# A change to a kernel

A Trainium2 kernel in Tile. Each change is traced through the code before it is run; then its result is given, and at the end why.

## The inputs

From the reference program:

~~~python
D_MODEL = 2048
BATCH = 1
SEQ = 256
DEPTH = 1
HEAD_DIM = 128
N_ATTN_HEADS = 8
ATTN_WIDTH = N_ATTN_HEADS * HEAD_DIM
N_CONV_GROUPS = 8
CONV_CH = N_CONV_GROUPS * HEAD_DIM
MIX_WIDTH = ATTN_WIDTH + CONV_CH
IN_COLS = 3 * ATTN_WIDTH + 2 * CONV_CH
CONV_K = 31
MOBA_BLOCK = 256
MOBA_TOPK = 3
Q_CHUNK = 128
D_FF = -(-8 * D_MODEL // (3 * 256)) * 256
N_MOD = 6
RMS_EPS = 1e-6
LN_EPS = 1e-5
NEG_INF = -1e30
CHUNK = 64
N_META = 16
D_ATTN = D_MODEL // 2
ATTN_HEADS = D_ATTN // HEAD_DIM
POOL_WINDOWS = (2, 4, 8, 16)
N_POOL_GROUPS = len(POOL_WINDOWS)
D_POOL = D_MODEL // 2
POOL_GROUP_DIM = D_POOL // N_POOL_GROUPS
D_FF_2 = 11 * D_MODEL // 4
CONV_WIDTH = 3
Q_BLOCK = 128
EPS = 1e-6
SPLIT_SIZES = (D_ATTN, D_ATTN, D_ATTN, ATTN_HEADS, D_POOL, D_MODEL, D_MODEL)
SPLIT_IDX = tuple(int(i) for i in np.cumsum(SPLIT_SIZES)[:-1])
D_IN = sum(SPLIT_SIZES)
F_OFF = 3 * D_ATTN
_drawn_inputs = setup_inputs
def setup_inputs(seed=0):
    out = dict(first_inputs(seed))
    for name, value in second_inputs(seed + 1).items():
        if name != "x":
            out[name + "_2"] = value
    return out
def setup_inputs(seed=0):
    import zlib
    import numpy as np
    out = dict(_drawn_inputs(seed))
    spreads = {}
    factors = {'mix_pre_g': 7.378,
     'mix_post_g': 7.185,
     'conv_b': 4.908,
     'conv_ln_g': 7.377,
     'conv_ln_b': 8.0,
     'ffn_pre_g': 5.957,
     'ffn_post_g': 7.903,
     'mix_pre_g_2': 3.217,
     'mix_post_g_2': 11.642,
     'ffn_pre_g_2': 9.057,
     'ffn_conv_b_2': 21.383,
     'ffn_post_g_2': 65.15}
    for name, (base, spread) in spreads.items():
        noise = np.random.default_rng([zlib.crc32(name.encode()), seed]).standard_normal(out[name].shape)
        drawn = base * np.exp(spread * noise) if base else spread * noise
        out[name] = __import__('jax').numpy.asarray(drawn.astype(out[name].dtype))
    for name, factor in factors.items():
        out[name] = (out[name] * factor).astype(out[name].dtype)
    return out
~~~

## The kernel

This version passes the check below. Parts that the changes do not touch are left out, as marked.

~~~python
from contextlib import ExitStack
import concourse.bass as bass
import concourse.tile as tile
from concourse import mybir
from concourse._compat import with_exitstack
F32 = mybir.dt.float32
FR = mybir.dt.float32r
BF = mybir.dt.bfloat16
AF = mybir.ActivationFunctionType
ALU = mybir.AluOpType
AX = mybir.AxisListType
D = 2048
KT = D // 128
S = 256
H = 8
HD = 128
CK = 31
DFF = 5632
FT = DFF // 128
NM = 16
L2 = NM + S
SCALE = HD ** -0.5
RMS_EPS = 1e-6
LN_EPS = 1e-5
NEG = -1e30
KO1 = 6
KO2 = 6
QKB = 3.6
WOB = 2.9
THIRDS = ((0, 4), (4, 8), (8, 11))
def _columns(spec):
    off, at = 0, {}
    for name, n in spec:
        at[name] = slice(off, off + n)
        off += n
    return at, off
C1, NC1 = _columns((
    ("ident", 128), ("ada_b", 96), ("mix_pre", 16), ("mix_post", 16),
))
C2, NC2 = _columns((
    ("mask", L2), ("conv_w", 8 * CK), ("conv_b", 8), ("ln_g", 8), ("ln_b", 8),
    ("ffn_pre", 16), ("ffn_post", 16),
    ("mix_pre_2", 16), ("mix_post_2", 16), ("ffn_pre_2", 16),
    ("bq", 8), ("bk", 8), ("bv", 8), ("bu", 8), ("bga", 16), ("bgp", 16), ("bf", 1),
    ("pool_scale", 8), ("conv_w_2", 3 * 88), ("conv_b_2", 88), ("meta_last", 32), ("meta_mask", NM),
))
@with_exitstack
def tile_two_blocks(ctx: ExitStack, tc: tile.TileContext, x, c, col1, col2, meta_t, ada, w_in_ko, w_in_t,
                    w_v, w_out_1, ffn_ko_1, ffn_half_1, ffn_up_1, ffn_dn_1, w_in_ko_2, w_f_2, w_in_t_2, pool_w_2,
                    w_gates_2, w_po_2, w_out_2, post_rows_2, ffn_ko_2, ffn_up_2, ffn_dn_2, out):
    nc = tc.nc
    cst = ctx.enter_context(tc.tile_pool(name="cst", bufs=1))
    slab = ctx.enter_context(tc.tile_pool(name="slab", bufs=1))
    wp = ctx.enter_context(tc.tile_pool(name="wp", bufs=4))
    tp = ctx.enter_context(tc.tile_pool(name="tp", bufs=4))
    sp = ctx.enter_context(tc.tile_pool(name="sp", bufs=4))
    ps = ctx.enter_context(tc.tile_pool(name="ps", bufs=1, space=bass.MemoryType.PSUM))
    V, A, PE = nc.vector, nc.scalar, nc.tensor
    def acc():
        return ps.tile([128, 512], F32, name="acc", tag="acc", bufs=6)
    def small_ps():
        return ps.tile([128, 512], F32, name="sps", tag="sps", bufs=2)
    def tmp():
        return tp.tile([128, 512], F32, name="tmp", tag="tmp")
    def col(n=2):
        return sp.tile([128, n], F32, name=f"col{n}", tag=f"col{n}")
    def take(tag):
        return slab.tile([128, 4352], F32, name=tag, tag=tag)
    def view(t, k, n, off=0):
        return t[:, off:off + k * n].rearrange("p (k n) -> p k n", n=n)
    def raw(src, n):
        t = wp.tile([128, 2048], F32, name="raw", tag="raw")
        nc.sync.dma_start(t[:, :n], src)
        return t
    def split(src, n):
        hi = wp.tile([128, 1024], FR, name="whi", tag="whi", bufs=3)
        lo = wp.tile([128, 1024], FR, name="wlo", tag="wlo", bufs=3)
        A.copy(hi[:, :n], src)
        V.tensor_sub(lo[:, :n], src, hi[:, :n].bitcast(F32))
        return hi, lo
    def split_act(hi, lo, src):
        A.copy(hi.bitcast(FR), src)
        V.tensor_sub(lo.bitcast(FR), src, hi)
    def mm3(o, wh, wl, xh, xl, start, stop):
        PE.matmul(o, lhsT=wh, rhs=xh, start=start, stop=False)
        PE.matmul(o, lhsT=wh, rhs=xl, start=False, stop=False)
        PE.matmul(o, lhsT=wl, rhs=xh, start=False, stop=stop)
    bgq, debt = [], [0.0]
    def later(cost, f):
        bgq.append((cost, f))
    def bg(us):
        debt[0] = min(debt[0] + us, us) if not bgq else debt[0] + us
        while bgq and debt[0] > 0:
            cost, f = bgq.pop(0)
            debt[0] -= cost
            f()
    def bg_all():
        while bgq:
            bgq.pop(0)[1]()
        debt[0] = 0.0
    def gemm_t(o, src, xh, xl, k0=0, nk=16):
        r = raw(src, nk * 128)
        for h in range(0, nk, 8):
            hi, lo = split(r[:, h * 128:(h + 8) * 128], 1024)
            for i in range(8):
                k = k0 + h + i
                s = slice(i * 128, i * 128 + 128)
                mm3(o, hi[:, s], lo[:, s], xh(k), xl(k), h + i == 0, h + i == nk - 1)
    def gemm_t32(o, src, x):
        r = raw(src, 2048)
        for k in range(KT):
            PE.matmul(o, lhsT=r[:, k * 128:k * 128 + 128], rhs=x[:, k], start=k == 0, stop=k == KT - 1)
    def gemm_n(o0, o1, src, xh, xl, ks, start, stop):
        r = raw(src, 2048)
        for h in range(2):
            hi, lo = split(r[:, h * 1024:(h + 1) * 1024], 1024)
            for i in range(2):
                k = ks[2 * h + i]
                s = slice(i * 512, i * 512 + 512)
                st = start and h + i == 0
                sp_ = stop and h == 1 and i == 1
                for t, o in ((0, o0), (1, o1)):
                    q = slice(t * 128, t * 128 + 128)
                    PE.matmul(o, lhsT=xh(k)[:, q], rhs=hi[:, s], start=st, stop=False)
                    PE.matmul(o, lhsT=xh(k)[:, q], rhs=lo[:, s], start=False, stop=False)
                    PE.matmul(o, lhsT=xl(k)[:, q], rhs=hi[:, s], start=False, stop=sp_)
    k1 = cst.tile([128, NC1], F32, name="k1")
    k2 = cst.tile([128, NC2], F32, name="k2")
    X = cst.tile([128, 2, D], F32, name="X")
    cb = cst.tile([128, D], F32, name="cb")
    ones = cst.tile([128, 128], F32, name="ones")
    mean_c = cst.tile([128, 128], F32, name="mean_c")
    mhalf = cst.tile([128, 16], F32, name="mhalf")
    junk_v = cst.tile([128, 512], BF, name="junk_v")
    junk_a = cst.tile([128, 512], BF, name="junk_a")
    hm = cst.tile([128, KT, NM], F32, name="hm")
    crow = wp.tile([128, 2048], F32, name="raw", tag="raw")
    nc.sync.dma_start(crow[0:1], c)
    nc.sync.dma_start(k1, col1)
    for t in range(2):
        for h in range(2):
            nc.sync.dma_start(X[:, t, h * 1024:(h + 1) * 1024], x[t, :, h * 1024:(h + 1) * 1024])
    V.memset(ones, 1.0)
# ... lines 144 to 146 left out
    def kc(name):
        return k1[:, C1[name]] if name in C1 else k2[:, C2[name]]
    ada_b = kc("ada_b").rearrange("p (m k) -> p m k", k=16)
    def rsqrt(o, ss, n, eps):
        m = col(16)
        w = ss.shape[1]
        V.tensor_scalar(m[:, :w], ss, 1.0 / n, eps, op0=ALU.mult, op1=ALU.add)
        nc.gpsimd.tensor_tensor(o, m[:, :w], mhalf[:, :w], op=ALU.pow)
    def diag(rs):
        d = tp.tile([128, 2, 128], F32, name="diag", tag="diag", bufs=2)
        for t in range(2):
            V.tensor_scalar(d[:, t], ident, rs[:, t:t + 1], None, op0=ALU.mult)
        return d
    def sumsq_x(ss):
        for t in range(2):
            for q in range(4):
                A.activation(junk_a, X[:, t, q * 512:(q + 1) * 512], AF.Square, accum_out=ss[:, t, q:q + 1])
    def rstd_of(ss, n=D):
        s2, rs = col(2), col(2)
        V.tensor_reduce(s2, ss, axis=AX.X, op=ALU.add)
        rsqrt(rs, s2, n, RMS_EPS)
        return rs
    def ss_tile():
        return sp.tile([128, 2, 4], F32, name="ss4", tag="ss4")
    def norm_t(d, k):
        p = small_ps()
        for t in range(2):
            PE.matmul(p[:, t * 128:t * 128 + 128], lhsT=X[:, t, k * 128:k * 128 + 128], rhs=d[:, t],
                      start=True, stop=True)
        return p[:, :256]
    def ada_acc(m, k, o):
        r = raw(ada[m, k], 2048)
        for q in range(4):
            s = slice(q * 512, q * 512 + 512)
            V.scalar_tensor_tensor(junk_v, r[:, s], 1.0, cb[:, s], op0=ALU.mult, op1=ALU.mult,
                                   accum_out=o[:, q:q + 1])
    def scale_shift(msc, msh, gname, k, s):
        a = sp.tile([128, 2, 4], F32, name="ada4", tag="ada4")
        def end():
            ada_acc(msh, k, a[:, 1])
            r = col(2)
            V.tensor_reduce(r, a, axis=AX.X, op=ALU.add)
            V.tensor_add(s[:, 1:2], r[:, 1:2], ada_b[:, msh, k:k + 1])
            V.tensor_add(r[:, 0:1], r[:, 0:1], ada_b[:, msc, k:k + 1])
            V.scalar_tensor_tensor(s[:, 0:1], r[:, 0:1], 1.0, kc(gname)[:, k:k + 1], op0=ALU.add, op1=ALU.mult)
        return (lambda: ada_acc(msc, k, a[:, 0])), end
    def scsh():
        return sp.tile([128, 2], F32, name="scsh", tag="scsh", bufs=18)
    def gain_rows(G, m, post):
        ga = sp.tile([128, KT, 4], F32, name="gacc", tag="gacc", bufs=1)
        gc = sp.tile([128, KT], F32, name="gcol", tag="gcol", bufs=1)
        def one(k):
            ada_acc(m, k, ga[:, k])
        def chunk(q):
            s = slice(4 * q, 4 * q + 4)
            V.tensor_reduce(gc[:, s], ga[:, s], axis=AX.X, op=ALU.add)
            V.tensor_add(gc[:, s], gc[:, s], ada_b[:, m, s])
            V.tensor_mul(gc[:, s], gc[:, s], kc(post)[:, s])
            rows_from(G, gc, q)
        for q in range(4):
            for k in range(4 * q, 4 * q + 4):
                later(2.5, lambda k=k: one(k))
            later(1.2, lambda q=q: chunk(q))
    def rows_from(G, gc, q):
        d4 = tmp()
        for i in range(4):
            V.tensor_scalar(d4[:, i * 128:i * 128 + 128], ident, gc[:, 4 * q + i:4 * q + i + 1], None, op0=ALU.mult)
        p = small_ps()
        PE.matmul(p, lhsT=ones, rhs=d4, start=True, stop=True)
        A.copy(G[:, q * 512:(q + 1) * 512], p)
    def residual(yg, ssy):
        rs = rstd_of(ssy)
        ssx = ss_tile()
        for t in range(2):
            for q in range(4):
                s = slice(q * 512, q * 512 + 512)
                V.scalar_tensor_tensor(X[:, t, s], yg[:, t, s], rs[:, t:t + 1], X[:, t, s],
                                       op0=ALU.mult, op1=ALU.add)
                A.activation(junk_a, X[:, t, s], AF.Square, accum_out=ssx[:, t, q:q + 1])
        return ssx
    ssx = ss_tile()
    sumsq_x(ssx)
    for q in range(4):
        p = small_ps()
        PE.matmul(p, lhsT=ones[0:1, :], rhs=crow[0:1, q * 512:(q + 1) * 512], start=True, stop=True)
        A.activation(cb[:, q * 512:(q + 1) * 512], p, AF.Silu)
    dg = diag(rstd_of(ssx))
    HA, HB = take("HA"), take("HB")
    hh, hl = view(HA, KT, 256), view(HB, KT, 256)
    Cb = take("C")
    h32 = view(Cb, KT, 256)
    Bb = take("B")
    upad = view(Bb, 8, 286)
    V.memset(upad[:, :, 0:30], 0.0)
    Ab = take("A")
    cy = view(Ab, 8, 256)
    vt = view(Ab, 2, 1024, 2048)
    def hhf(k):
        return hh[:, k].bitcast(FR)
    def hlf(k):
        return hl[:, k].bitcast(FR)
    def h_tile(k, s, dgt):
        p = norm_t(dgt, k)
        V.tensor_scalar(h32[:, k], p, s[:, 0:1], s[:, 1:2], op0=ALU.mult, op1=ALU.add)
        split_act(hh[:, k], hl[:, k], h32[:, k])
    def glu(i, p):
        sg = tmp()
        A.activation(sg[:, :256], p[:, 256:], AF.Sigmoid)
        V.tensor_mul(upad[:, i, 30:], sg[:, :256], p[:, :256])
    cw = kc("conv_w").rearrange("p (i k) -> p i k", k=CK)
    def conv_taps(i, t0, t1):
        for t in range(t0, t1):
            u = upad[:, i, t:t + 256]
            if t == 0:
                V.tensor_scalar(cy[:, i], u, cw[:, i, 0:1], kc("conv_b")[:, i:i + 1], op0=ALU.mult, op1=ALU.add)
            else:
                V.scalar_tensor_tensor(cy[:, i], u, cw[:, i, t:t + 1], cy[:, i], op0=ALU.mult, op1=ALU.add)
    def conv_queue(i):
        for t0 in range(0, CK, 8):
            later(3.1, lambda t0=t0: conv_taps(i, t0, min(CK, t0 + 8)))
    accs = [acc() for _ in range(KO1)]
    for k in range(KT):
        s = scsh()
        for f in scale_shift(1, 0, "mix_pre", k, s):
            f()
        if k == 0:
            nc.sync.dma_start(k2, col2)
        h_tile(k, s, dg)
        w = raw(w_in_ko[k], 12 * 128)
        for i in range(KO1):
            for g in range(2):
                o = (2 * i + g) * 128
                PE.matmul(accs[i][:, g * 256:g * 256 + 256], lhsT=w[:, o:o + 128], rhs=h32[:, k],
                          start=k == 0 and g == 0, stop=k == KT - 1 and g == 1)
    for i in range(KO1):
        glu(i, accs[i])
        conv_queue(i)
    for i in range(KO1, 8):
        p = acc()
        for g in range(2):
            gemm_t32(p[:, g * 256:g * 256 + 256], w_in_t[2 * (i - KO1) + g], h32)
            bg(6.0)
        glu(i, p)
        conv_queue(i)
    for n in range(2):
        o = [acc(), acc()]
        for kq in range(4):
            w = raw(w_v[n, kq], 2048)
            for i in range(4):
                k = 4 * kq + i
                for t in range(2):
                    PE.matmul(o[t], lhsT=h32[:, k, t * 128:t * 128 + 128], rhs=w[:, i * 512:i * 512 + 512],
                              start=k == 0, stop=k == KT - 1)
            bg(6.5)
        for t in range(2):
            A.copy(vt[:, t, n * 512:n * 512 + 512], o[t])
    mh, ml = {}, {}
    def mix_slabs():
        mh[0], ml[0] = view(take("C"), KT, 256), view(take("D"), KT, 256)
    def ln_mean():
        p = small_ps()
        for i in range(8):
            PE.matmul(p[:, :256], lhsT=mean_c, rhs=cy[:, i], start=i == 0, stop=i == 7)
        for i in range(8):
            V.tensor_sub(cy[:, i], cy[:, i], p[:, :256])
    def ln_rest():
        p = small_ps()
        for i in range(8):
            sq = tmp()
            A.activation(sq[:, :256], cy[:, i], AF.Square)
            for t in range(2):
                PE.matmul(p[:, t:t + 1], lhsT=sq[:, t * 128:t * 128 + 128], rhs=ones[:, 0:1],
                          start=i == 0 and t == 0, stop=i == 7 and t == 1)
        rs = col(2)
        rsqrt(rs, p[:, 0:2], 1024, LN_EPS)
        d = diag(rs)
        pb = small_ps()
        PE.matmul(pb[:, :256], lhsT=ones, rhs=d, start=True, stop=True)
        rb = tmp()
        A.copy(rb[:, :256], pb[:, :256])
        for i in range(8):
            t = tmp()
            V.tensor_mul(t[:, :256], cy[:, i], rb[:, :256])
            A.activation(t[:, 256:], t[:, :256], AF.Silu, scale=kc("ln_g")[:, i:i + 1], bias=kc("ln_b")[:, i:i + 1])
            split_act(mh[0][:, 8 + i], ml[0][:, 8 + i], t[:, 256:])
    mix_slabs()
    later(3.0, ln_mean)
    later(6.0, ln_rest)
    sc2 = [scsh() for _ in range(KT)]
    have = []
    def sc2_queue(k):
        a, b = scale_shift(4, 3, "ffn_pre", k, sc2[k])
        later(2.6, a)
        later(2.6, b)
        later(0.0, lambda: have.append(k))
    for k in range(8):
        sc2_queue(k)
    mask = kc("mask")
    m1 = mask[:, 16:272]
    def softmax(s_ap, o_ap, msk, cq=None):
        n = s_ap.shape[0]
        if cq is None:
            V.scalar_tensor_tensor(o_ap, s_ap, SCALE, msk, op0=ALU.mult, op1=ALU.add)
        else:
            V.scalar_tensor_tensor(o_ap, s_ap, cq, msk, op0=ALU.add, op1=ALU.add)
        prob(o_ap, n)
    def prob(o_ap, n):
        mx, sm = col(1), col(1)
        mx, sm = mx[:n], sm[:n]
        V.tensor_reduce(mx, o_ap, axis=AX.X, op=ALU.max, negate=True)
        A.activation(o_ap, o_ap, AF.Exp, bias=mx, accum_out=sm)
        V.reciprocal(sm, sm)
        A.activation(o_ap, o_ap, AF.Copy, scale=sm)
    def attn_head(h, qt, kt):
        p = small_ps()
        PE.matmul(p[:, 0:128], lhsT=qt[:, 0:128], rhs=kt[:, 0:128], start=True, stop=True)
        PE.matmul(p[:, 128:384], lhsT=qt[:, 128:256], rhs=kt, start=True, stop=True)
        s = tmp()
        softmax(p[:, 0:128], s[:, 0:128], m1[:, 128:256])
        softmax(p[:, 128:384], s[:, 128:384], m1)
        pt = small_ps()
        for i in range(3):
            PE.transpose(pt[:, i * 128:i * 128 + 128], s[:, i * 128:i * 128 + 128], ident)
        pts = tmp()
        A.copy(pts[:, :384], pt[:, :384])
        po = small_ps()
        hs = slice(h * 128, h * 128 + 128)
        PE.matmul(po[:, 0:256], lhsT=vt[:, 0, hs], rhs=pts[:, 0:256], start=True, stop=False)
        PE.matmul(po[:, 128:256], lhsT=vt[:, 1, hs], rhs=pts[:, 256:384], start=False, stop=True)
        split_act(mh[0][:, h], ml[0][:, h], po[:, :256])
    qk = view(Bb, 8, 256, 8 * 286)
    for h in range(H):
        p = acc()
        j = 2 * (8 - KO1) + 2 * h
        for g in range(2):
            gemm_t(p[:, g * 256:g * 256 + 256], w_in_t[j + g], hhf, hlf)
            bg(QKB)
        qt, kt = qk[:, 2 * (h % 4)], qk[:, 2 * (h % 4) + 1]
        A.copy(qt, p[:, :256])
        A.copy(kt, p[:, 256:])
        attn_head(h, qt, kt)
    while len(bgq) > 24:
        bgq.pop(0)[1]()
    left, bgq[:] = bgq[:], []
    y = view(take("A"), 2, D)
    G = take("B")
    gain_rows(G, 2, "mix_post")
    bgq += left
    ssy = ss_tile()
    def mhf(k):
        return mh[0][:, k].bitcast(FR)
    def mlf(k):
        return ml[0][:, k].bitcast(FR)
    def y_out(y, G, o, t, n, ssy):
        s = slice(n * 512, n * 512 + 512)
        A.activation(junk_a, o, AF.Square, accum_out=ssy[:, t, n:n + 1])
        V.tensor_mul(y[:, t, s], o, G[:, s])
    for n in range(4):
        o = [acc(), acc()]
        order = (0, 2, 3, 1)
        for i, kq in enumerate(order):
            gemm_n(o[0], o[1], w_out_1[n, kq], mhf, mlf, range(4 * kq, 4 * kq + 4), i == 0, i == 3)
            bg(WOB)
        for t in range(2):
            y_out(y, G, o[t], t, n, ssy)
    def down(src, ah, al, y, k0, k1, base, first, last, G, ssy, us=0.0):
        for n in range(4):
            o = [acc(), acc()]
            for kq in range(k0, k1):
                gemm_n(o[0], o[1], src[n, kq], ah, al, range(4 * kq - base, 4 * kq - base + 4), kq == k0, kq == k1 - 1)
                bg(us)
            s = slice(n * 512, n * 512 + 512)
            for t in range(2):
                if first:
                    A.copy(y[:, t, s], o[t])
                elif not last:
                    V.tensor_add(y[:, t, s], y[:, t, s], o[t])
                else:
                    V.tensor_add(y[:, t, s], y[:, t, s], o[t])
                    A.activation(junk_a, y[:, t, s], AF.Square, accum_out=ssy[:, t, n:n + 1])
                    V.tensor_mul(y[:, t, s], y[:, t, s], G[:, s])
    dg = diag(rstd_of(residual(y, ssy)))
    HA, HB = take("HA"), take("HB")
    hh, hl = view(HA, KT, 256), view(HB, KT, 256)
    def ffn_h1(k):
        while k not in have:
            bgq.pop(0)[1]()
        p = norm_t(dg, k)
        t = tmp()
        V.tensor_scalar(t[:, :256], p, sc2[k][:, 0:1], sc2[k][:, 1:2], op0=ALU.mult, op1=ALU.add)
        split_act(hh[:, k], hl[:, k], t[:, :256])
    act = {}
    def actf(w):
        return lambda k: act[w][:, k].bitcast(FR)
    def swiglu(j, p, q=None):
        t = tmp()
        if q is not None:
            u = tmp()
            V.tensor_add(u, p, q)
            p = u
        A.activation(t[:, :256], p[:, :256], AF.Silu)
        V.tensor_mul(t[:, 256:], t[:, :256], p[:, 256:])
        split_act(act["h"][:, j], act["l"][:, j], t[:, 256:])
    def ahead(prod, ks, body, n=2):
        ks = list(ks)
        for k in ks[:n]:
            prod(k)
        for i, k in enumerate(ks):
            if i + n < len(ks):
                prod(ks[i + n])
            body(k)
    for k in range(8, KT):
        sc2_queue(k)
    part = [view(take(t), 8, 512) for t in ("A", "B")]
    act["h"], act["l"] = view(take("C"), 16, 256), view(take("D"), 16, 256)
    for half in range(2):
        ks = range(8 * half, 8 * half + 8)
        accs = [acc() for _ in range(KO1)]
        def body(k):
            r = raw(ffn_ko_1[k], 12 * 128)
            for h in range(2):
                hi, lo = split(r[:, h * 768:(h + 1) * 768], 768)
                for i in range(6):
                    g = i % 2
                    mm3(accs[3 * h + i // 2][:, g * 256:g * 256 + 256], hi[:, i * 128:i * 128 + 128],
                        lo[:, i * 128:i * 128 + 128], hhf(k), hlf(k), k == ks[0] and g == 0, k == ks[-1] and g == 1)
            if half == 0:
                bg(1.0)
        ahead(ffn_h1, ks, body)
        for j in range(16):
            if j < KO1:
                p = accs[j]
            else:
                p = acc()
                r = raw(ffn_half_1[half, j - KO1], 2048)
                for g in range(2):
                    hi, lo = split(r[:, g * 1024:(g + 1) * 1024], 1024)
                    for i, k in enumerate(ks):
                        mm3(p[:, g * 256:g * 256 + 256], hi[:, i * 128:i * 128 + 128], lo[:, i * 128:i * 128 + 128],
                            hhf(k), hlf(k), i == 0, i == 7)
                if half == 0:
                    bg(2.6)
            q = part[j // 8][:, j % 8]
            if half == 0:
                A.copy(q, p)
            else:
                swiglu(j, p, q)
    y = view(take("A"), 2, D)
    G = take("B")
    gain_rows(G, 5, "ffn_post")
    def meta():
        mt = tmp()
        nc.sync.dma_start(mt[:, :256], meta_t)
        sq = tmp()
        A.activation(sq[:, :256], mt[:, :256], AF.Square)
        p = small_ps()
# ... lines 503 to 506 left out
        for k in range(KT):
            V.scalar_tensor_tensor(hm[:, k], mt[:, k * 16:k * 16 + 16], kc("mix_pre_2")[:, k:k + 1], rs,
                                   op0=ALU.mult, op1=ALU.mult)
    later(8.0, meta)
    ssy = ss_tile()
    for ti, (k0, k1_) in enumerate(THIRDS):
        if ti:
            act["h"], act["l"] = view(take("C"), 16, 256), view(take("D"), 16, 256)
            for j in range(4 * k0, 4 * k1_):
                p = acc()
                for g in range(2):
                    gemm_t(p[:, g * 256:g * 256 + 256], ffn_up_1[j - 16, g], hhf, hlf)
                    bg(2.0)
                swiglu(j - 4 * k0, p)
        down(ffn_dn_1, actf("h"), actf("l"), y, k0, k1_, 4 * k0, ti == 0, ti == 2, G, ssy, 2.0)
    bg_all()
    dg = diag(rstd_of(residual(y, ssy)))
    HA, HB = take("HA"), take("HB")
    hh, hl = view(HA, KT, L2), view(HB, KT, L2)
# ... lines 526 to 528 left out
    def norm_split(k, p, g, hk, lk):
        A.activation(hk.bitcast(FR), p, AF.Copy, scale=g)
        V.scalar_tensor_tensor(lk.bitcast(FR), p, g, hk, op0=ALU.mult, op1=ALU.subtract)
    def from14(k):
        return hh[:, k, 14:].bitcast(FR)
    def from14l(k):
        return hl[:, k, 14:].bitcast(FR)
# ... lines 536 to 543 left out
    accs = [acc() for _ in range(KO2)]
    def body(k):
        r = raw(w_in_ko_2[k], 768)
        hi, lo = split(r[:, :768], 768)
        for i in range(KO2):
            mm3(accs[i][:, :L2], hi[:, i * 128:i * 128 + 128], lo[:, i * 128:i * 128 + 128], hhf(k), hlf(k),
                k == 0, k == KT - 1)
    ahead(lambda k: norm_split(k, norm_t(dg, k), gp2[:, k:k + 1], hh[:, k, 16:], hl[:, k, 16:]), range(KT), body)
    def u_out(i, p):
        A.activation(up2[(i // 2) % 2][:, i % 2, 16:], p[:, :L2], AF.Identity, bias=kc("bu")[:, i:i + 1])
# ... lines 554 to 571 left out
    rw = raw(pool_w_2, 2048)
    def pool_mm(g, hi, lo):
        dh, dl = dsplit[g % 2]
        for n in range(2):
            p = acc()
            for k in range(2):
                o = ((g % 2) * 2 + k) * 256 + n * 128
                mm3(p[:, :258], hi[:, o:o + 128], lo[:, o:o + 128], dh[:, k].bitcast(FR), dl[:, k].bitcast(FR),
                    k == 0, k == 1)
            i = 2 * g + n
            norm_split(i, p[:, :258], kc("pool_scale")[:, i:i + 1], plh[:, i], pll[:, i])
    fb = view(take("B"), 2, 528)[0:8]
    ncT = sp.tile([8, L2], F32, name="ncT", tag="ncT", bufs=1)
    nck = sp.tile([128, 2, 8], F32, name="nck", tag="nck", bufs=1)
# ... lines 586 to 622 left out
    Bb = take("B")
    vk = view(Bb, 2, 1024)
    vm = Bb[0:16, 2048:3072]
    def v_out(h, p):
        t = tmp()
        A.activation(t[:, :L2], p[:, :L2], AF.Identity, bias=kc("bv")[:, h:h + 1])
        q = small_ps()
        for i in range(2):
            PE.transpose(q[:, i * 128:i * 128 + 128], t[:, 16 + 128 * i:144 + 128 * i], ident)
        PE.transpose(q[0:16, 256:384], t[:, 0:16], ident)
        hs = slice(h * 128, h * 128 + 128)
        A.copy(vk[:, :, hs], q[:, 0:256].rearrange("p (t d) -> p t d", d=128))
        A.copy(vm[:, hs], q[0:16, 256:384])
# ... lines 636 to 645 left out
    bqs = sp.tile([128, 8], F32, name="bqs", tag="bqs", bufs=1)
# ... lines 647 to 671 left out
        hs = slice(h * 128, h * 128 + 128)
# ... lines 673 to 676 left out
    def attn_meta():
# ... lines 678 to 680 left out
        cd = sp.tile([8, 8, 2], F32, name="cd", tag="cd", bufs=1)
# ... lines 682 to 713 left out
    def plane(t):
        return lambda k: t[:, k].bitcast(FR)
# ... lines 716 to 718 left out
        ga = tmp()
# ... lines 720 to 733 left out
    G = take("HA")
    nc.sync.dma_start(G[:, :D], bass.AP(tensor=post_rows_2.tensor, offset=post_rows_2.offset, ap=[[0, 128], [1, D]]))
    y = view(take("D"), 2, D)
    ym = sp.tile([128, KT, 2], F32, name="ym", tag="ym", bufs=1)
# ... lines 738 to 752 left out
    def col_rms(src):
        sq = sp.tile([128, 2, KT], F32, name="sq2", tag="sq2", bufs=1)
        s2 = col(2)
        V.tensor_mul(sq, src.rearrange("p k t -> p t k"), src.rearrange("p k t -> p t k"))
        V.tensor_reduce(s2, sq, axis=AX.X, op=ALU.add)
        p = small_ps()
        PE.matmul(p[:, 0:2], lhsT=ones, rhs=s2, start=True, stop=True)
        rs = col(2)
        rsqrt(rs, p[:, 0:2], D, RMS_EPS)
        return rs.rearrange("p (o t) -> p o t", o=1).to_broadcast([128, KT, 2])
    def gcol(name):
        return kc(name).rearrange("p (k o) -> p k o", o=1).to_broadcast([128, KT, 2])
# ... lines 765 to 771 left out
    dg = diag(rstd_of(residual(y, ssy)))
    HA, HB = take("HA"), take("HB")
    hh, hl = view(HA, KT, 258), view(HB, KT, 258)
    split_act(hh[:, :, 0:2], hl[:, :, 0:2], ym)
    fp2 = kc("ffn_pre_2")
    cw2 = kc("conv_w_2").rearrange("p (j k) -> p j k", k=3)
    def conv3(o, p, j):
        A.activation(o, p[:, 0:256], AF.Identity, scale=cw2[:, j, 0:1], bias=kc("conv_b_2")[:, j:j + 1])
        V.scalar_tensor_tensor(o, p[:, 1:257], cw2[:, j, 1:2], o, op0=ALU.mult, op1=ALU.add)
        V.scalar_tensor_tensor(o, p[:, 2:258], cw2[:, j, 2:3], o, op0=ALU.mult, op1=ALU.add)
    def geglu(j, slot, pg, pv):
        t = tmp()
        conv3(t[:, :256], pg, j)
        A.activation(t[:, :256], t[:, :256], AF.Gelu_apprx_tanh)
        conv3(t[:, 256:], pv, FT + j)
        V.tensor_mul(t[:, 256:], t[:, 256:], t[:, :256])
        split_act(act["h"][:, slot], act["l"][:, slot], t[:, 256:])
    accs = [acc() for _ in range(KO2)]
    def body(k):
        r = raw(ffn_ko_2[k], 768)
        hi, lo = split(r[:, :768], 768)
        for i in range(KO2):
            mm3(accs[i][:, :258], hi[:, i * 128:i * 128 + 128], lo[:, i * 128:i * 128 + 128], hhf(k), hlf(k),
                k == 0, k == KT - 1)
    ahead(lambda k: norm_split(k, norm_t(dg, k), fp2[:, k:k + 1], hh[:, k, 2:], hl[:, k, 2:]), range(KT), body)
    y = view(take("C"), 2, D)
    G = take("D")
    nc.sync.dma_start(G[:, :D], bass.AP(tensor=post_rows_2.tensor, offset=post_rows_2.offset + D, ap=[[0, 128], [1, D]]))
    ssy = ss_tile()
    for ti, (k0, k1_) in enumerate(THIRDS):
        act["h"], act["l"] = view(take("A"), 16, 256), view(take("B"), 16, 256)
        for j in range(4 * k0, 4 * k1_):
            if j < KO2 // 2:
                pg, pv = accs[2 * j], accs[2 * j + 1]
            else:
                pg, pv = acc(), acc()
                gemm_t(pg[:, :258], ffn_up_2[j - KO2 // 2, 0], hhf, hlf)
                gemm_t(pv[:, :258], ffn_up_2[j - KO2 // 2, 1], hhf, hlf)
            geglu(j, j - 4 * k0, pg, pv)
        down(ffn_dn_2, actf("h"), actf("l"), y, k0, k1_, 4 * k0, ti == 0, ti == 2, G, ssy)
    rs = rstd_of(ssy)
    for t in range(2):
        for q in range(2):
            s = slice(q * 1024, q * 1024 + 1024)
            V.scalar_tensor_tensor(X[:, t, s], y[:, t, s], rs[:, t:t + 1], X[:, t, s], op0=ALU.mult, op1=ALU.add)
            nc.sync.dma_start(out[t, :, s], X[:, t, s])
def _stationary(w):
    k, n = w.shape
    return w.reshape(k // 128, 128, n // 128, 128).transpose(2, 1, 0, 3)
def _moving(w):
    k, n = w.shape
    return w.reshape(k // 512, 4, 128, n // 512, 512).transpose(3, 0, 2, 1, 4)
def _cols(v):
    return v.reshape(-1, 128).T
def _layout(a):
    import numpy as np
    def z(*shape):
        return np.zeros(shape, np.float32)
    o = {}
    o["x"] = a["x"].reshape(2, 128, D)
    o["c"] = a["c"].reshape(1, D)
    mask = np.where(np.arange(L2)[None, :] - 144 <= np.arange(128)[:, None], 0.0, NEG).astype(np.float32)
    b2 = a["b_in_2"][0]
    mm = z(128, NM)
# ... lines 836 to 838 left out
    vals = {
        "ident": np.eye(128, dtype=np.float32), "ada_b": _cols(a["ada_b"][0]),
        "mix_pre": _cols(a["mix_pre_g"][0]), "mix_post": _cols(a["mix_post_g"][0]),
        "mask": mask,
        "conv_w": a["conv_w"][0].reshape(CK, 8, 128).transpose(2, 1, 0).reshape(128, -1),
        "conv_b": _cols(a["conv_b"][0]), "ln_g": _cols(a["conv_ln_g"][0]), "ln_b": _cols(a["conv_ln_b"][0]),
        "ffn_pre": _cols(a["ffn_pre_g"][0]), "ffn_post": _cols(a["ffn_post_g"][0]),
# ... lines 846 to 849 left out
        "pool_scale": _cols(a["pool_scale_2"][0]),
        "conv_w_2": a["ffn_conv_w_2"][0].reshape(3, 88, 128).transpose(2, 1, 0).reshape(128, -1),
        "conv_b_2": _cols(a["ffn_conv_b_2"][0]),
        "meta_mask": mm,
        "meta_last": a["meta_tokens_2"][14:16].reshape(2, KT, 128).transpose(2, 1, 0).reshape(128, -1),
    }
    o["col1"] = np.concatenate([vals[n] for n in C1], axis=1)
    o["col2"] = np.concatenate([vals[n] for n in C2], axis=1)
    o["meta_t"] = a["meta_tokens_2"].reshape(NM, KT, 128).transpose(2, 1, 0).reshape(128, -1)
    o["ada"] = a["ada_w"][0].reshape(D, 6, KT, 128).transpose(1, 2, 3, 0)
    w = _stationary(a["w_in"][0])
    wq, wk, wa, wg = w[0:8], w[8:16], w[24:32], w[32:40]
    ag = np.stack([wa, wg], axis=1)
    o["w_in_ko"] = ag[:KO1].transpose(3, 2, 0, 1, 4).reshape(KT, 128, -1)
    qk = np.stack([wq, wk], axis=1)
    o["w_in_t"] = np.concatenate([ag[KO1:].reshape(-1, 128, D), qk.reshape(-1, 128, D)])
    o["w_v"] = _moving(a["w_in"][0][:, 2048:3072]).reshape(2, 4, 128, 2048)
    o["w_out_1"] = _moving(a["w_out"][0]).reshape(4, 4, 128, 2048)
    gu = np.stack([_stationary(a["w_gate"][0]), _stationary(a["w_up"][0])], axis=1)
    o["ffn_ko_1"] = gu[:KO1].transpose(3, 2, 0, 1, 4).reshape(KT, 128, -1)
    o["ffn_half_1"] = gu[KO1:16].reshape(16 - KO1, 2, 128, 2, 8, 128).transpose(3, 0, 2, 1, 4, 5).reshape(2, 16 - KO1, 128, 2048)
    o["ffn_up_1"] = gu[16:].reshape(FT - 16, 2, 128, 2048)
    o["ffn_dn_1"] = _moving(a["w_down"][0]).reshape(4, 11, 128, 2048)
    w2 = a["w_in_2"][0]
    u = _stationary(w2[:, 3080:4104])
    o["w_in_ko_2"] = u[:KO2].transpose(2, 1, 0, 3).reshape(KT, 128, -1)
    f = z(D, 128)
    f[:, :H] = w2[:, 3072:3080]
    o["w_f_2"] = _stationary(f).reshape(128, 2048)
    q, k, v = (_stationary(w2[:, i * 1024:(i + 1) * 1024]).reshape(8, 128, 2048) for i in range(3))
    o["w_in_t_2"] = np.concatenate([u[KO2:].reshape(-1, 128, 2048), v, np.stack([q, k], axis=1).reshape(16, 128, 2048)])
    o["pool_w_2"] = a["pool_w_2"][0].reshape(4, 2, 128, 256).transpose(2, 0, 1, 3).reshape(128, 2048)
    ga, gp = (_stationary(w2[:, i:i + D]).reshape(KT, 128, 2048) for i in (4104, 6152))
    o["w_gates_2"] = np.stack([ga, gp], axis=1)
    ao, po = (_stationary(a[n][0]).reshape(KT, 128, 1024) for n in ("w_attn_o_2", "w_pool_o_2"))
    o["w_po_2"] = np.concatenate([po, ao], axis=2)
    o["w_out_2"] = _stationary(a["w_out_2"][0]).reshape(KT, 128, 2048)
    o["post_rows_2"] = np.stack([a["mix_post_g_2"][0], a["ffn_post_g_2"][0]])
    up = _stationary(a["w_ffn_up_2"][0])
    gv = np.stack([up[:FT], up[FT:]], axis=1)
    o["ffn_ko_2"] = gv[:KO2 // 2].transpose(3, 2, 0, 1, 4).reshape(KT, 128, -1)
    o["ffn_up_2"] = gv[KO2 // 2:].reshape(FT - KO2 // 2, 2, 128, 2048)
    o["ffn_dn_2"] = _moving(a["w_ffn_down_2"][0]).reshape(4, 11, 128, 2048)
    return o
_INS = ["x", "c", "col1", "col2", "meta_t", "ada", "w_in_ko", "w_in_t", "w_v", "w_out_1", "ffn_ko_1", "ffn_half_1", "ffn_up_1",
        "ffn_dn_1", "w_in_ko_2", "w_f_2", "w_in_t_2", "pool_w_2", "w_gates_2", "w_po_2", "w_out_2", "post_rows_2",
        "ffn_ko_2", "ffn_up_2", "ffn_dn_2"]
_OUTS = [((2, 128, D), "float32")]
def kernel(**inputs):
    import numpy as _np
    import concourse.bacc as _bacc
    import concourse.tile as _tile
    from concourse import mybir as _mybir
    from concourse.bass_utils import run_bass_kernel_spmd as _run
# ... lines 904 to 906 left out
    for name in _INS:
        a = _np.ascontiguousarray(laid[name])
        arrays[f"in_{name}_dram"] = a
        args.append(nc.dram_tensor(f"in_{name}_dram", a.shape, _mybir.dt.from_np(a.dtype), kind="ExternalInput").ap())
    for i, (shape, dtype) in enumerate(_OUTS):
        dt = _mybir.dt.from_np(_np.dtype(dtype))
        args.append(nc.dram_tensor(f"out_{i}_dram", shape, dt, kind="ExternalOutput").ap())
    with _tile.TileContext(nc) as tc:
        tile_two_blocks(tc, *args)
    r = _run(nc, [arrays], core_ids=[0])
    return r.results[0]["out_0_dram"].reshape(1, S, D)
~~~

## The check

Each version is built for the chip and then run in the instruction-level simulator with its race detector on. The run must end, and the outputs must be finite and agree with the reference within bounds. A version can fail by a data race, a semaphore race, a deadlock, NaN or inf, wrong values, a read of memory that it has not written, or a refusal by the build. The simulator fills memory that was never written with NaN and refuses most reads of bytes that still belong to an earlier tile. Tile gives a tile its slot at its first write; tiles of one tag take their slots in the order in which the code first writes them, while other ready work may be reordered; a deadlock over slots is found when the kernel is built. The race detector takes semaphore waits and drains, with what follows from them, as order. Queue order serves between TensorE's matmuls and transposes, except in the row-tile case below; on another engine it does not order a compute instruction's write after an earlier compute instruction's read, whatever the distance. It also counts as data races, when nothing orders them, two engines on one PSUM bank and 32-partition quadrant, reads included; two matmuls from different row tiles of one tiling mode into one bank and quadrant; and two Pool instructions in which different Q7 cores both read or both write the same 16 partitions, the cores being counted from each operand's start partition. A wait on an engine's compute instruction covers its earlier compute instructions. Most reads of SBUF or PSUM bytes last written under another tensor's name are refused, padding included.

## Change 1, to the kernel above

~~~diff
--- before.py
+++ after.py
@@ -25,7 +25,8 @@
 NEG = -1e30
 KO1 = 6
 KO2 = 6
-QKB = 3.6
+S1B = 3.0
+QKB = 5.5
 WOB = 2.9
 THIRDS = ((0, 4), (4, 8), (8, 11))
 def _columns(spec):
@@ -45,7 +46,7 @@
     ("pool_scale", 8), ("conv_w_2", 3 * 88), ("conv_b_2", 88), ("meta_last", 32), ("meta_mask", NM),
 ))
 @with_exitstack
-def tile_two_blocks(ctx: ExitStack, tc: tile.TileContext, x, c, col1, col2, meta_t, ada, w_in_ko, w_in_t,
+def tile_two_blocks(ctx: ExitStack, tc: tile.TileContext, x, c, col1, col2, meta_t, ada, w_in_ko, w_in_half,
                     w_v, w_out_1, ffn_ko_1, ffn_half_1, ffn_up_1, ffn_dn_1, w_in_ko_2, w_f_2, w_in_t_2, pool_w_2,
                     w_gates_2, w_po_2, w_out_2, post_rows_2, ffn_ko_2, ffn_up_2, ffn_dn_2, out):
     nc = tc.nc
@@ -85,7 +86,10 @@
         PE.matmul(o, lhsT=wh, rhs=xh, start=start, stop=False)
         PE.matmul(o, lhsT=wh, rhs=xl, start=False, stop=False)
         PE.matmul(o, lhsT=wl, rhs=xh, start=False, stop=stop)
-    bgq, debt = [], [0.0]
+    bgq, debt, have = [], [0.0], []
+    def need(what):
+        while what not in have:
+            bgq.pop(0)[1]()
     def later(cost, f):
         bgq.append((cost, f))
     def bg(us):
@@ -131,7 +135,7 @@
     ones = cst.tile([128, 128], F32, name="ones")
     mean_c = cst.tile([128, 128], F32, name="mean_c")
     mhalf = cst.tile([128, 16], F32, name="mhalf")
-    junk_v = cst.tile([128, 512], BF, name="junk_v")
+    junk_v = cst.tile([128, 1024], BF, name="junk_v")
     junk_a = cst.tile([128, 512], BF, name="junk_a")
     hm = cst.tile([128, KT, NM], F32, name="hm")
     crow = wp.tile([128, 2048], F32, name="raw", tag="raw")
@@ -176,12 +180,12 @@
         return p[:, :256]
     def ada_acc(m, k, o):
         r = raw(ada[m, k], 2048)
-        for q in range(4):
-            s = slice(q * 512, q * 512 + 512)
+        for q in range(2):
+            s = slice(q * 1024, q * 1024 + 1024)
             V.scalar_tensor_tensor(junk_v, r[:, s], 1.0, cb[:, s], op0=ALU.mult, op1=ALU.mult,
                                    accum_out=o[:, q:q + 1])
     def scale_shift(msc, msh, gname, k, s):
-        a = sp.tile([128, 2, 4], F32, name="ada4", tag="ada4")
+        a = sp.tile([128, 2, 2], F32, name="ada2", tag="ada2")
         def end():
             ada_acc(msh, k, a[:, 1])
             r = col(2)
@@ -193,7 +197,7 @@
     def scsh():
         return sp.tile([128, 2], F32, name="scsh", tag="scsh", bufs=18)
     def gain_rows(G, m, post):
-        ga = sp.tile([128, KT, 4], F32, name="gacc", tag="gacc", bufs=1)
+        ga = sp.tile([128, KT, 2], F32, name="gacc", tag="gacc", bufs=1)
         gc = sp.tile([128, KT], F32, name="gcol", tag="gcol", bufs=1)
         def one(k):
             ada_acc(m, k, ga[:, k])
@@ -203,6 +207,7 @@
             V.tensor_add(gc[:, s], gc[:, s], ada_b[:, m, s])
             V.tensor_mul(gc[:, s], gc[:, s], kc(post)[:, s])
             rows_from(G, gc, q)
+            have.append(("G", m, q))
         for q in range(4):
             for k in range(4 * q, 4 * q + 4):
                 later(2.5, lambda k=k: one(k))
@@ -231,16 +236,16 @@
         PE.matmul(p, lhsT=ones[0:1, :], rhs=crow[0:1, q * 512:(q + 1) * 512], start=True, stop=True)
         A.activation(cb[:, q * 512:(q + 1) * 512], p, AF.Silu)
     dg = diag(rstd_of(ssx))
-    HA, HB = take("HA"), take("HB")
-    hh, hl = view(HA, KT, 256), view(HB, KT, 256)
-    Cb = take("C")
-    h32 = view(Cb, KT, 256)
+    h32 = view(take("C"), KT, 256)
+    hs = take("D")
+    hh, hl = view(hs, 8, 256), view(hs, 8, 256, 2048)
     Bb = take("B")
     upad = view(Bb, 8, 286)
     V.memset(upad[:, :, 0:30], 0.0)
     Ab = take("A")
     cy = view(Ab, 8, 256)
     vt = view(Ab, 2, 1024, 2048)
+    p_ag, p_qk = view(take("HA"), 8, 512), view(take("HB"), 8, 512)
     def hhf(k):
         return hh[:, k].bitcast(FR)
     def hlf(k):
@@ -248,11 +253,13 @@
     def h_tile(k, s, dgt):
         p = norm_t(dgt, k)
         V.tensor_scalar(h32[:, k], p, s[:, 0:1], s[:, 1:2], op0=ALU.mult, op1=ALU.add)
-        split_act(hh[:, k], hl[:, k], h32[:, k])
+        if k < 8:
+            split_act(hh[:, k], hl[:, k], h32[:, k])
     def glu(i, p):
-        sg = tmp()
-        A.activation(sg[:, :256], p[:, 256:], AF.Sigmoid)
-        V.tensor_mul(upad[:, i, 30:], sg[:, :256], p[:, :256])
+        t, sg = tmp(), tmp()
+        V.tensor_add(t, p_ag[:, i], p)
+        A.activation(sg[:, :256], t[:, 256:], AF.Sigmoid)
+        V.tensor_mul(upad[:, i, 30:], sg[:, :256], t[:, :256])
     cw = kc("conv_w").rearrange("p (i k) -> p i k", k=CK)
     def conv_taps(i, t0, t1):
         for t in range(t0, t1):
@@ -265,7 +272,7 @@
         for t0 in range(0, CK, 8):
             later(3.1, lambda t0=t0: conv_taps(i, t0, min(CK, t0 + 8)))
     accs = [acc() for _ in range(KO1)]
-    for k in range(KT):
+    for k in range(8):
         s = scsh()
         for f in scale_shift(1, 0, "mix_pre", k, s):
             f()
@@ -277,32 +284,63 @@
             for g in range(2):
                 o = (2 * i + g) * 128
                 PE.matmul(accs[i][:, g * 256:g * 256 + 256], lhsT=w[:, o:o + 128], rhs=h32[:, k],
-                          start=k == 0 and g == 0, stop=k == KT - 1 and g == 1)
+                          start=k == 0 and g == 0, stop=k == 7 and g == 1)
     for i in range(KO1):
-        glu(i, accs[i])
-        conv_queue(i)
-    for i in range(KO1, 8):
+        A.copy(p_ag[:, i], accs[i])
+    def h_later(k):
+        s = scsh()
+        a, b = scale_shift(1, 0, "mix_pre", k, s)
+        later(2.4, a)
+        later(2.4, b)
+        later(0.8, lambda: h_tile(k, s, dg))
+    for k in range(8, KT):
+        h_later(k)
+    for j in range(10):
         p = acc()
+        r = raw(w_in_half[j], 2048)
         for g in range(2):
-            gemm_t32(p[:, g * 256:g * 256 + 256], w_in_t[2 * (i - KO1) + g], h32)
-            bg(6.0)
+            hi, lo = split(r[:, g * 1024:(g + 1) * 1024], 1024)
+            for k in range(8):
+                mm3(p[:, g * 256:g * 256 + 256], hi[:, k * 128:k * 128 + 128], lo[:, k * 128:k * 128 + 128],
+                    hhf(k), hlf(k), k == 0, k == 7)
+        A.copy(p_ag[:, KO1 + j] if j < 8 - KO1 else p_qk[:, j - (8 - KO1)], p)
+        bg(S1B)
+    for n in range(2):
+        o = [acc(), acc()]
+        for kq in range(2):
+            gemm_n(o[0], o[1], w_v[n, kq], hhf, hlf, range(4 * kq, 4 * kq + 4), kq == 0, kq == 1)
+            bg(S1B)
+        for t in range(2):
+            A.copy(vt[:, t, n * 512:n * 512 + 512], o[t])
+    bg_all()
+    def half_pair(p, j):
+        r = raw(w_in_half[10 + j], 2048)
+        for g in range(2):
+            for k in range(8):
+                o = (g * 8 + k) * 128
+                PE.matmul(p[:, g * 256:g * 256 + 256], lhsT=r[:, o:o + 128], rhs=h32[:, 8 + k],
+                          start=k == 0, stop=k == 7)
+    for i in range(8):
+        p = acc()
+        half_pair(p, i)
         glu(i, p)
         conv_queue(i)
+        bg(5.5)
+    mh, ml = {}, {}
+    mh[0], ml[0] = view(take("HA"), KT, 256), view(take("D"), KT, 256)
     for n in range(2):
         o = [acc(), acc()]
-        for kq in range(4):
-            w = raw(w_v[n, kq], 2048)
+        for kq in range(2):
+            w = raw(w_v[n, 2 + kq], 2048)
             for i in range(4):
-                k = 4 * kq + i
+                k = 8 + 4 * kq + i
                 for t in range(2):
                     PE.matmul(o[t], lhsT=h32[:, k, t * 128:t * 128 + 128], rhs=w[:, i * 512:i * 512 + 512],
-                              start=k == 0, stop=k == KT - 1)
-            bg(6.5)
+                              start=k == 8, stop=k == KT - 1)
+            bg(5.8)
         for t in range(2):
-            A.copy(vt[:, t, n * 512:n * 512 + 512], o[t])
-    mh, ml = {}, {}
-    def mix_slabs():
-        mh[0], ml[0] = view(take("C"), KT, 256), view(take("D"), KT, 256)
+            s = slice(n * 512, n * 512 + 512)
+            V.tensor_add(vt[:, t, s], vt[:, t, s], o[t])
     def ln_mean():
         p = small_ps()
         for i in range(8):
@@ -329,11 +367,10 @@
             V.tensor_mul(t[:, :256], cy[:, i], rb[:, :256])
             A.activation(t[:, 256:], t[:, :256], AF.Silu, scale=kc("ln_g")[:, i:i + 1], bias=kc("ln_b")[:, i:i + 1])
             split_act(mh[0][:, 8 + i], ml[0][:, 8 + i], t[:, 256:])
-    mix_slabs()
     later(3.0, ln_mean)
     later(6.0, ln_rest)
+    later(0.0, lambda: have.append("ln"))
     sc2 = [scsh() for _ in range(KT)]
-    have = []
     def sc2_queue(k):
         a, b = scale_shift(4, 3, "ffn_pre", k, sc2[k])
         later(2.6, a)
@@ -374,24 +411,22 @@
         PE.matmul(po[:, 0:256], lhsT=vt[:, 0, hs], rhs=pts[:, 0:256], start=True, stop=False)
         PE.matmul(po[:, 128:256], lhsT=vt[:, 1, hs], rhs=pts[:, 256:384], start=False, stop=True)
         split_act(mh[0][:, h], ml[0][:, h], po[:, :256])
-    qk = view(Bb, 8, 256, 8 * 286)
+    qk = view(Bb, 4, 512, 8 * 286)
     for h in range(H):
         p = acc()
-        j = 2 * (8 - KO1) + 2 * h
-        for g in range(2):
-            gemm_t(p[:, g * 256:g * 256 + 256], w_in_t[j + g], hhf, hlf)
-            bg(QKB)
-        qt, kt = qk[:, 2 * (h % 4)], qk[:, 2 * (h % 4) + 1]
-        A.copy(qt, p[:, :256])
-        A.copy(kt, p[:, 256:])
+        half_pair(p, 8 + h)
+        t = qk[:, h % 4]
+        V.tensor_add(t, p_qk[:, h], p)
+        qt, kt = t[:, :256], t[:, 256:]
+        bg(QKB)
         attn_head(h, qt, kt)
-    while len(bgq) > 24:
-        bgq.pop(0)[1]()
+    need("ln")
     left, bgq[:] = bgq[:], []
     y = view(take("A"), 2, D)
     G = take("B")
     gain_rows(G, 2, "mix_post")
     bgq += left
+    debt[0] = 0.0
     ssy = ss_tile()
     def mhf(k):
         return mh[0][:, k].bitcast(FR)
@@ -407,6 +442,7 @@
         for i, kq in enumerate(order):
             gemm_n(o[0], o[1], w_out_1[n, kq], mhf, mlf, range(4 * kq, 4 * kq + 4), i == 0, i == 3)
             bg(WOB)
+        need(("G", 2, n))
         for t in range(2):
             y_out(y, G, o[t], t, n, ssy)
     def down(src, ah, al, y, k0, k1, base, first, last, G, ssy, us=0.0):
@@ -429,8 +465,7 @@
     HA, HB = take("HA"), take("HB")
     hh, hl = view(HA, KT, 256), view(HB, KT, 256)
     def ffn_h1(k):
-        while k not in have:
-            bgq.pop(0)[1]()
+        need(k)
         p = norm_t(dg, k)
         t = tmp()
         V.tensor_scalar(t[:, :256], p, sc2[k][:, 0:1], sc2[k][:, 1:2], op0=ALU.mult, op1=ALU.add)
@@ -860,9 +895,10 @@
     w = _stationary(a["w_in"][0])
     wq, wk, wa, wg = w[0:8], w[8:16], w[24:32], w[32:40]
     ag = np.stack([wa, wg], axis=1)
-    o["w_in_ko"] = ag[:KO1].transpose(3, 2, 0, 1, 4).reshape(KT, 128, -1)
+    o["w_in_ko"] = ag[:KO1].transpose(3, 2, 0, 1, 4).reshape(KT, 128, -1)[:8]
     qk = np.stack([wq, wk], axis=1)
-    o["w_in_t"] = np.concatenate([ag[KO1:].reshape(-1, 128, D), qk.reshape(-1, 128, D)])
+    pr = np.concatenate([ag, qk]).reshape(16, 2, 128, 2, 8, 128).transpose(3, 0, 2, 1, 4, 5).reshape(2, 16, 128, 2048)
+    o["w_in_half"] = np.concatenate([pr[0, KO1:], pr[1]])
     o["w_v"] = _moving(a["w_in"][0][:, 2048:3072]).reshape(2, 4, 128, 2048)
     o["w_out_1"] = _moving(a["w_out"][0]).reshape(4, 4, 128, 2048)
     gu = np.stack([_stationary(a["w_gate"][0]), _stationary(a["w_up"][0])], axis=1)
@@ -891,7 +927,7 @@
     o["ffn_up_2"] = gv[KO2 // 2:].reshape(FT - KO2 // 2, 2, 128, 2048)
     o["ffn_dn_2"] = _moving(a["w_ffn_down_2"][0]).reshape(4, 11, 128, 2048)
     return o
-_INS = ["x", "c", "col1", "col2", "meta_t", "ada", "w_in_ko", "w_in_t", "w_v", "w_out_1", "ffn_ko_1", "ffn_half_1", "ffn_up_1",
+_INS = ["x", "c", "col1", "col2", "meta_t", "ada", "w_in_ko", "w_in_half", "w_v", "w_out_1", "ffn_ko_1", "ffn_half_1", "ffn_up_1",
         "ffn_dn_1", "w_in_ko_2", "w_f_2", "w_in_t_2", "pool_w_2", "w_gates_2", "w_po_2", "w_out_2", "post_rows_2",
         "ffn_ko_2", "ffn_up_2", "ffn_dn_2"]
 _OUTS = [((2, 128, D), "float32")]
~~~

### Trace

1. Hunks in order.
- Constants: `S1B = 3.0`, `QKB = 5.5`, pacing only. `w_in_t` becomes `w_in_half`.
- `have` moves up and `need` pops `bgq` until a marker appears.
- `junk_v` becomes [128,1024] bf16. `ada_acc` runs 2×1024. `ada2` is [128,2,2], `gacc` is [128,16,2]. `chunk` appends `("G", m, q)`.
- Slab tags: `h32` in C, `hh`/`hl` (8 k-tiles each) in D, `p_ag` in HA, `p_qk` in HB.
- `h_tile` splits only k<8. `glu` adds `p_ag`.
- The first loop runs k 0..7 and copies `accs` to `p_ag`. `h_later` queues k 8..15.
- Ten half-K pairs, half-K V through `gemm_n`, `half_pair`, `mh` in HA and `ml` in D, second-half V added into `vt`.
- `"ln"` marker, `qk` as [4,512], `need` calls, new layout.

2. Layout. `ag` and `qk` are each (8,2,128,16,128). The concatenation is (16,2,128,16,128), reshaped to (pair,g,p,half,8,128) and transposed to (half,pair,p,g,k,m). A row's column is g*1024+k*128+m. This matches `r[:, g * 1024:...]` then `k * 128`, and `o = (g * 8 + k) * 128`. `pr[0, 6:]` gives 10 entries: j=0,1 are ag pairs 6,7 into `p_ag[:, 6+j]`, and j=2..9 are qk heads 0..7 into `p_qk[:, j-2]`. Entry 10+i is pair i of half 1, and 18+h is head h; the last, 25, lies within 26 entries. `w_v[n, 2+kq]` holds k 8..15. The indices agree.

3. Slab lifetimes, one slot per tag.
- HA: `p_ag` is written for i 0..5 by the copies and 6,7 by j=0,1. Its last read is `glu(7, p)`. `take("HA")` for `mh` follows that loop. Its first write is in `ln_rest` or `attn_head`, both later.
- D: the last reads of `hh`/`hl` are the first-half `gemm_n` for V. `ml` is first written later.
- HB: the last read of `p_qk` is at h=7, and the FFN retakes HB afterwards.
- C: `h32` is last read in `half_pair(p, 15)`, and C is retaken for `act`.
- `hhf` closes over `hh`, which is rebound before the FFN uses it.
- Sizes: `hl` ends at 4096. `qk` spans 2288..4336 ≤ 4352, clear of `upad` (0..2288).
No tile needs a slot whose holder has a later reader.

4. Is `h32[:, 8+k]` written before `half_pair` reads it? `bg_all()` precedes the first `half_pair` and drains the 24 `h_later` items. `dg` (tag `diag`, bufs=2) is read until then, and the next `diag` is in `ln_rest`, which takes the second slot. `scsh` (18 slots): 8+8 tiles are written and released by their `h_tile`, then the 16 `sc2` tiles fit.

5. Rotating slots.
- `raw` has 4 slots. Every `bg` call comes after all readers of the current `r` are traced.
- `ada2`: `a` is written by the first closure and finished by `end`, the next queue item. With eight tiles created up front, first writes still come one after another, so at most one or two are live.
- `tmp`: `glu` takes two tiles, both finished inside the call.
- `acc` has 6 slots. `accs` fill all six and are released by the copies to `p_ag`. In the V loops `o` holds 2 while background items use only `small_ps`.
- `small_ps` has 2 slots. `bg(QKB)` runs before `attn_head`, so `ln_rest` (p, pb) and `attn_head` (p, pt, po) do not interleave in trace order. `p` is released by the softmax reads before `po` needs its slot.

6. PSUM flags. The Trainium skill, "PSUM — Partial Sum Buffer", says a start matmul clears the written-bits of the whole bank but leaves the data.
- First loop: start only at k=0,g=0; g=1 finds clear bits and overwrites. The stop moved to k=7,g=1 consistently.
- j loop and `half_pair`: g=0 finishes its 8 k before g=1 starts. The second start clears bits while columns 0..255 keep finished data, and nothing accumulates there again.
- `gemm_n`: start at kq=0,h+i=0 per bank, stop at kq=1,h=1,i=1, with k = ks[0..3], up to 7 < 8. `xh(k)[:, q]` is 128 columns of a 256-wide tile.
- Second V half: start at k=8, stop at 15.
Each bank has one reading engine: ScalarE copy, or VectorE add.

7. Operands. `V.tensor_add(t, p_ag[:, i], p)`, `V.tensor_add(t, p_qk[:, h], p)` and the `vt` add each have one PSUM input, the limit the same page sets, and all start at partition 0. The fp32 `half_pair` matmuls have N=256 and read plain fp32 `h32`. The float32r matmuls read `hh`/`hl`, written through `.bitcast(FR)` in `split_act`. The new D tile holds only float32r-written data. `mh` in HA is a fresh tile. `glu`'s `tensor_mul` now has two SBUF inputs, both in quadrant 0.

8. Background counting around attention. Eight `conv_queue` calls give 32 items costing 99.2 in total.
- In the glu loop, i=0 queues 4 items and `bg(5.5)` runs two. Total credit is 8×5.5=44, then 4×5.8=23.2, about 22 items, leaving about 10 conv items.
- Heads add 8×5.5=44: roughly 10 conv items (31), `ln_mean`, `ln_rest` near h=6 or 7.
Does `qk` at slot h%4 clash with convs reading `upad`? The ranges are disjoint (step 3), and the reuse at h=4 is a tracked write after the reads of head 0. Does `take("A")`/`take("B")` meet a pending conv or ln item? `need("ln")` pops every conv item, `ln_mean` and `ln_rest` first, since they precede the marker in the queue. What goes to `left` is only `sc2` work, touching neither slab.

9. `G` before `y_out`. `need(("G", 2, n))` forces `chunk(n)`, which writes `G[:, n*512:...]`, before `y_out` reads it. The gain items stand first in `bgq`, so the pop cannot run dry. `ga[:, k]` is [128,2] with both columns written by q=0,1, and the reduce reads exactly those. `a[:, 0]` and `a[:, 1]` are likewise fully written. `need(k)` compares ints against ints, tuples and a string without false hits. For k 8..15 the markers are queued before the FFN loop.

10. The second `gain_rows(G, 5, ...)` is consumed at ti=2. The 20 items plus `meta` cost about 53, against the credit of 2.0 per call over 16+32+16+… calls; costs and credits are unchanged, and they finish in ti=1.

11. Space per partition. `junk_v` grows 1024 B. `gacc` shrinks 128 B. The six slab tags already existed. The sum: slabs 6×17408=104448, raw 32768, whi/wlo 24576, tmp 8192, diag 2048, X 16384, cb 8192, k1 1024, k2 about 4.7 KiB, ones/mean_c 1024, junk_v 2048, junk_a 1024, hm 1024. That is about 207,500 B plus about 3–4 KiB of small `sp` tiles, against about 212,800 B usable. Allocations in lines left out (attn_head_2, pool_group, forget) cannot be added; the printed ones leave roughly 2 KiB.

12. Weighing. Indices, accumulation flags and slab hand-overs close, and splitting K into halves keeps fp32-level accuracy. The riskiest new access is the retake of A and B while conv and ln work is queued, closed by `need("ln")`. Next is the HA hand-over from `p_ag` to `mh`, closed by its place after the glu loop. The remaining exposure is the thin SBUF margin. The forecast is a pass.

Verdict before the run: it passes the check (chance of passing: 73 in 100).

### Result

The version passed the check.

## Why change 1 passed

A near version read memory that it had not written, or went out of bounds:

~~~text
RuntimeError: Attempt to read data for sbuf tensor B_2340 (id: 320) accessed memory that's potentially conflicting with
  - B_125 (line 69, id: 24)
~~~

From that version to this one:

~~~diff
--- before.py
+++ after.py
@@ -87,5 +87,8 @@
         PE.matmul(o, lhsT=wh, rhs=xl, start=False, stop=False)
         PE.matmul(o, lhsT=wl, rhs=xh, start=False, stop=stop)
-    bgq, debt = [], [0.0]
+    bgq, debt, have = [], [0.0], []
+    def need(what):
+        while what not in have:
+            bgq.pop(0)[1]()
     def later(cost, f):
         bgq.append((cost, f))
@@ -205,4 +208,5 @@
             V.tensor_mul(gc[:, s], gc[:, s], kc(post)[:, s])
             rows_from(G, gc, q)
+            have.append(("G", m, q))
         for q in range(4):
             for k in range(4 * q, 4 * q + 4):
@@ -366,5 +370,4 @@
     later(3.0, ln_mean)
     later(6.0, ln_rest)
-    have = []
     later(0.0, lambda: have.append("ln"))
     sc2 = [scsh() for _ in range(KT)]
@@ -418,6 +421,5 @@
         bg(QKB)
         attn_head(h, qt, kt)
-    while "ln" not in have:
-        bgq.pop(0)[1]()
+    need("ln")
     left, bgq[:] = bgq[:], []
     y = view(take("A"), 2, D)
@@ -425,4 +427,5 @@
     gain_rows(G, 2, "mix_post")
     bgq += left
+    debt[0] = 0.0
     ssy = ss_tile()
     def mhf(k):
@@ -440,4 +443,5 @@
             gemm_n(o[0], o[1], w_out_1[n, kq], mhf, mlf, range(4 * kq, 4 * kq + 4), i == 0, i == 3)
             bg(WOB)
+        need(("G", 2, n))
         for t in range(2):
             y_out(y, G, o[t], t, n, ssy)
@@ -462,6 +466,5 @@
     hh, hl = view(HA, KT, 256), view(HB, KT, 256)
     def ffn_h1(k):
-        while k not in have:
-            bgq.pop(0)[1]()
+        need(k)
         p = norm_t(dg, k)
         t = tmp()
~~~

The weak place is `V.tensor_mul(y[:, t, s], o, G[:, s])` in `y_out`. `G = take("B")` is written only by the queued `chunk(q)`, and the code's `bg` pops items only while `debt[0] > 0`.

By hand count, the 111.2 of credit after `bg_all()` runs 113.4 of items, leaving a debt of -2.2. Four `bg(WOB)` calls add 11.6, giving 9.4. The four `one(k)` items cost 10.0, so in the near version `chunk(0)` was still queued when `y_out` read `G[:, 0:512]`.

The rule comes from the message and the check: most reads of bytes that still belong to an earlier tile are refused, this one included. `B_2340` is likely `G`, and `B_125` likely `Bb`, which held `upad` and `qk`.

`need(("G", 2, n))` pops the queue until `chunk` appends its marker, whatever the debt. By count, `debt[0] = 0.0` alone would also suffice (not run): 11.6 exceeds 10.0, and each later quarter adds 11.6 of credit against 11.2 of items, so with the reset each marker is already there when `need` looks. The kernel before the change had the same `y_out` and was protected only by pacing: credit 133.6 against cost 134.2 left -0.6, and 11.0 exceeds 10.0.

The pass is a simulator result and settles nothing about the chip.

The trace in hindsight. The forecast was right. Step 9 names the guarantee: `need(("G", 2, n))` forces `chunk(n)` before `y_out`.

Step 8 is false in "`need("ln")` pops every conv item": by count `bg(QKB)` runs `ln_rest` at h=6 and the marker at h=7, so the call pops nothing. Step 12 therefore ranked the wrong access as riskiest; the near version's fault lay at `G`, and no step mentions `debt[0] = 0.0`. Step 4 is loose in the same way in "drains the 24 `h_later` items": the 14 `bg(S1B)` calls give 42.0 of credit against 44.8 of items and run 23 of them, which leaves `bg_all()` only the last `h_tile`.

Step 11 is false in "k2 about 4.7 KiB": 1097 columns make 4388 B, and the listed items sum to 207,140 B. Its "3–4 KiB" was a guess beside left-out allocations. The build passing settles the space doubt.

To carry over. When a change alters the credits or costs of a trace-time work queue, check every tile whose first write is a queued item. Either a line forces that item before the first read, or the carried debt must be counted by hand up to that read.
